# A change to a kernel

A Trainium2 kernel in raw Bass. Each change is traced through the code before it is run; then its result is given, and at the end why.

## The inputs

From the reference program:

~~~python
D_MODEL = 1024
BATCH = 1
SEQ = 256
DEPTH = 2
N_A = DEPTH // 2
N_B = DEPTH - N_A
CONV_W = 3
N_HEADS = 8
HEAD_DIM = D_MODEL // N_HEADS
BLOCK = 256
TOPK = 3
Q_CHUNK = 32
ROT_DIM = HEAD_DIM // 4
ROPE_THETA = 500000.0
MEM_LEN = 256
MEM_HEADS = 4
MEM_HEAD_DIM = D_MODEL // MEM_HEADS
D_FF = ((8 * D_MODEL + 3 * 256 - 1) // (3 * 256)) * 256
EPS = 1e-6
DEPTH_2 = 1
DN_HEADS = 8
DN_HEAD_DIM = 128
DN_WIDTH = DN_HEADS * DN_HEAD_DIM
CONV_K = 5
CHUNK = 64
MLA_HEADS = 8
Q_LORA = 512
KV_LORA = 256
NOPE_DIM = 128
ROPE_DIM = 64
V_DIM = 128
QK_DIM = NOPE_DIM + ROPE_DIM
MLA_WIDTH = MLA_HEADS * V_DIM
ROPE_THETA_2 = 10000.0
Q_BLOCK = 128
N_EXPERTS = 16
CAPACITY_FACTOR = 2
D_EXPERT = 1024
N_BRANCHES = 2
N_MOD = 6
IN_SPLITS = (3 * DN_WIDTH,
             DN_WIDTH,
             2 * DN_HEADS,
             2 * DN_HEADS,
             Q_LORA,
             KV_LORA,
             ROPE_DIM,
             N_BRANCHES * D_MODEL)
N_IN = sum(IN_SPLITS)
def setup_inputs(seed=0):
    out = dict(first_inputs(seed))
    for name, value in second_inputs(seed + 1).items():
        if name != "x":
            out[name + "_2"] = value
    return out
def setup_inputs(seed=0):
    import zlib
    import numpy as np
    out = dict(_drawn_inputs(seed))
    spreads = {}
    factors = {'norm_mem': 8.0,
     'norm_memkv': 8.0,
     'norm_ffn': 3.278,
     'norm_final': 2.714,
     'kv_norm': 8.0,
     'b_mod_2': 4.165,
     'g_mix_2': 5.612,
     'a_log_2': 2.745,
     'dn_o_gain_2': 8.0,
     'q_gain_2': 8.0,
     'w_uq_2': 3.131,
     'kv_gain_2': 8.0,
     'g_ffn_2': 5.005}
    for name, (base, spread) in spreads.items():
        noise = np.random.default_rng([zlib.crc32(name.encode()), seed]).standard_normal(out[name].shape)
        drawn = base * np.exp(spread * noise) if base else spread * noise
        out[name] = __import__('jax').numpy.asarray(drawn.astype(out[name].dtype))
    for name, factor in factors.items():
        out[name] = (out[name] * factor).astype(out[name].dtype)
    return out
~~~

## The kernel

This version passes the check below. Parts that the changes do not touch are left out, as marked.

~~~python
import math
import concourse.bass as bass
import numpy as np
from concourse import mybir
ALU = mybir.AluOpType
ACT = mybir.ActivationFunctionType
F32 = mybir.dt.float32
F32R = mybir.dt.float32r
I32 = mybir.dt.int32
AX_X = mybir.AxisListType.X
P = 128
EPS = 1e-6
# ... lines 13 to 18 left out
D = 1024
KT = D // P
# ... lines 21 to 42 left out
    def do(self, fn, *after):
        self.n += 1
        def run(e):
            for sem, value in after:
                e.wait_ge(sem, value)
            fn(e).then_inc(self.sem, 1)
        self.ops.append(run)
        return (self.sem, self.n)
# ... lines 51 to 59 left out
    def link_but_one(self, ins, last=False):
# ... lines 61 to 64 left out
def build(nc, A, out):
    sbuf_at = {}
    top = [0]
    def place(name, shape, dt, offset=None):
        size = 4 * int(np.prod(shape[1:]))
        if offset is None:
            offset = top[0]
            top[0] += (size + 31) // 32 * 32
        sbuf_at[name] = offset
        return nc.alloc_sbuf_tensor_at(name, list(shape), dt, offset=BASE + offset)
    BASE = (nc.sbuf_base + 63) // 64 * 64
    S = {n: nc.alloc_semaphore(n) for n in (
        "pe_done", "act_done", "dve_done", "pool_done", "sp_done",
        "pe_chain", "act_chain", "dve_chain", "pool_chain",
        "hi_ready", "lo_ready", "chunk_used", "act_evac", "dve_evac")}
# ... lines 80 to 85 left out
    bank = [nc.alloc_psum_tensor(f"bank{b}", [P, BANK], F32) for b in range(8)]
    G = bank[:4]
    X = bank[4:]
# ... lines 89 to 96 left out
    ident = place("ident", [P, P], F32)
    ones = place("ones", [P, P], F32)
    vcol = place("vcol", [P, 256], F32)
    small = place("small", [P, 192], F32)
# ... lines 101 to 109 left out
    F0 = top[0]
# ... lines 111 to 115 left out
        bank = 0
# ... lines 117 to 153 left out
        (dst, src), = parts
# ... lines 155 to 190 left out
    def gemm(n, source, pe_chunk, act_chunk=None, dve_chunk=None, ready=(), act_ready=(),
# ... lines 192 to 199 left out
        st.bank = (b0 + n) % RING
# ... lines 201 to 230 left out
        def runner(split, chunk, waits, sem, evbase, links, chain):
            def run(e):
                def one(c, u):
                    splits(e, c, u, split)
                    if chunk is not None:
                        if isinstance(c, int) and c == 0:
                            for s_, v_ in waits:
                                e.wait_ge(s_, v_)
# ... lines 239 to 242 left out
                if chunk is not None and n >= 2 * RING:
                    for s_, v_ in waits:
                        e.wait_ge(s_, v_)
# ... lines 246 to 290 left out
                        wait_tile(e, k)
                    xs = slice(t * P, (t + 1) * P)
                    w0, w1 = whi[slot][:, k * width:(k + 1) * width], wlo[slot][:, k * width:(k + 1) * width]
                    e.matmul(dst, bh[:, k, xs], w0, start=(k == 0), stop=False)
                    e.matmul(dst, bh[:, k, xs], w1, start=False, stop=False)
                    ins = e.matmul(dst, bl[:, k, xs], w0, start=False, stop=(k == kts - 1))
            return ins
        return chunk
    def copy_fm(dst):
        flat = dst.rearrange("p k t -> p (k t)")
        return lambda e, c, u, ch: e.activation(flat[:, bass.ds(c * BANK, BANK)], G[u][:, :], ACT.Copy)
    def copy_tm(dst, width=256, first=0):
        return lambda e, c, u, ch: e.activation(
            dst[:, :, bass.ds(first + c * width, width)],
            G[u][:, 0:TT * width].rearrange("p (t n) -> p t n", t=TT), ACT.Copy)
    def add_tm(dst, width=256):
        def chunk(e, c, u, ch):
            d = dst[:, :, bass.ds(c * width, width)]
            return e.tensor_tensor(d, d, G[u][:, :].rearrange("p (t n) -> p t n", t=TT), ALU.add)
        return chunk
    VROWS = [("norm_mix", 16), ("norm_mem", 16), ("norm_memkv", 16), ("norm_ffn", 16),
             ("kv_norm", 8), ("conv_w", 24), ("g_mix_2", 8), ("g_ffn_2", 8), ("q_gain_2", 4),
             ("kv_gain_2", 2), ("dn_o_gain_2", 1), ("c_2", 8)]
    vat, r = {}, 0
    for n_, k_ in VROWS:
        vat[n_] = r
# ... lines 317 to 322 stand in the diff
    x_in = nc.alloc_semaphore("x_in")
    pos_in = nc.alloc_semaphore("positions_in")
    pos_i = place("pos_i", [ROPE_2, 2, SEQ], I32, offset=sbuf_at["a_hi"])
    pos_f = place("pos_f", [ROPE_2, 2, SEQ], F32, offset=sbuf_at["a_hi"] + 2048)
    ang = place("ang", [ROPE_2, 8, SEQ], F32, offset=sbuf_at["a_hi"] + 4096)
    def load_x(e):
        e.dma_start(x[:, :, :], A["x"][0].rearrange("(t p) d -> p t d", p=P)).then_inc(x_in, 16)
    act.raw(load_x)
    def load_vectors(e):
        for n_, k_ in VROWS:
            src = A[n_]
            flat = src.rearrange(" ".join("abc"[:len(src.shape)]) + " -> (" + " ".join("abc"[:len(src.shape)]) + ")")
            e.dma_start(vrow[vat[n_]:vat[n_] + k_, 0, :], flat.rearrange("(k p) -> k p", p=P)).then_inc(misc, 16)
# ... lines 336 to 346 stand in the diff
    t_eps = pool.do(lambda e: e.memset(eps[:, 0:1], 128 * EPS), t)
    pool.do(lambda e: e.memset(ident[:, :], 0.0))
    pool.do(lambda e: e.memset(swap1[:, :], 0.0))
    t = pool.do(lambda e: e.memset(swap2[:, :], 0.0))
    t_id = pool.do(lambda e: e.affine_select(out=ident[:, :], in_=ident[:, :], compare_op=ALU.not_equal,
                                             fill=1.0, base=0, pattern=[[-1, P]], channel_multiplier=1), t)
    for sw, n_ in ((swap1, ROT), (swap2, ROPE_2)):
        t = pool.do(lambda e, sw=sw, n_=n_: e.affine_select(
            out=sw[:, :], in_=sw[:, :], compare_op=ALU.not_equal, fill=-1.0, base=-(n_ // 2),
            pattern=[[-1, n_]], channel_multiplier=1), t)
        t = pool.do(lambda e, sw=sw, n_=n_: e.affine_select(
            out=sw[:, :], in_=sw[:, :], compare_op=ALU.not_equal, fill=1.0, base=n_ // 2,
            pattern=[[-1, n_]], channel_multiplier=1), t)
    t_swap = t
    act.raw(lambda e: e.wait_ge(*t_nh))
    for n_ in range(4):
        act.raw(lambda e, n_=n_: e.activation(small[:, 160 + n_:161 + n_], neg_half[:, 0:1], ACT.Copy).then_inc(S["act_evac"], 1))
        act.raw(lambda e, n_=n_: e.activation(small[:, 164 + n_:165 + n_], neg_half[:, 0:1], ACT.Copy).then_inc(S["chunk_used"], 1))
        dve.raw(lambda e, n_=n_: e.memset(small[:, 168 + n_:169 + n_], 0.0).then_inc(S["dve_evac"], 1))
        dve.raw(lambda e, n_=n_: e.memset(small[:, 172 + n_:173 + n_], 0.0).then_inc(S["lo_ready"], 1))
    xfree = {0: None, 1: None, 2: None, 3: None}
    def w5col(w, k):
        return vcol[:, 128 + w * 24 + k:129 + w * 24 + k]
    slot_of = {"n": 0}
    def rstd_rows(src, ready, width, half=None, by_act=False):
        s0 = (slot_of["n"] % 8) * 8
        slot_of["n"] += 1
        ss, rs = small[:, s0:s0 + 2], small[:, s0 + 2:s0 + 4]
        a_ = dve.do(lambda e: e.tensor_tensor_reduce(
            out=xn[:, 0, 0:width], in0=src[:, 0, :], in1=src[:, 0, :], scale=1.0, scalar=0.0,
# ... lines 377 to 380 left out
        if by_act:
            yy = small[:, s0 + 4:s0 + 6]
# ... lines 383 to 390 left out
    def norm_rows(src, ready, half=None, by_act=False):
        rs, t = rstd_rows(src, ready, D, half, by_act)
        t0 = dve.do(lambda e: e.tensor_scalar(xn[:, 0, :], src[:, 0, :], rs[:, 0:1], None, ALU.mult), t)
        t1 = act.do(lambda e: e.activation(xn[:, 1, :], src[:, 1, :], ACT.Copy, scale=rs[:, 1:2]), t)
        return [t0, t1]
    def turn_rows(src, ready):
        toks = []
        for j in range(KT // 2):
            w = list(ready) + [t_id] + ([xfree[j]] if xfree[j] else [])
            for kk in range(2):
                for t_ in range(TT):
                    k = 2 * j + kk
                    tp = pe.do(lambda e, j=j, kk=kk, k=k, t_=t_: e.transpose(
                        X[j][:, kk * SEQ + t_ * P:kk * SEQ + (t_ + 1) * P],
                        src[:, t_, k * P:(k + 1) * P], ident[:, :]), *w)
# ... lines 406 to 408 left out
    def split_features(toks, gain, bias, free, also=(), into=None, behind=None, whole=None):
        tls = []
        to_hi, to_lo = into or (h_hi, h_lo)
        for j in range(KT // 2):
            tp = toks[j]
            if bias is None:
                pair = [(2 * j + kk, X[j][:, kk * SEQ:(kk + 1) * SEQ]) for kk in range(2)]
                for k, xj in pair:
                    th = act.do(lambda e, k=k, xj=xj: e.activation(to_hi[:, k, :], xj, ACT.Copy, scale=gain(k)),
# ... lines 418 to 427 left out
            for kk in range(2):
                k = 2 * j + kk
                if j % 2:
                    te = act.do(lambda e, j=j, kk=kk, k=k, xt=xt: e.activation(
                        xt[:, kk, :], X[j][:, kk * SEQ:(kk + 1) * SEQ], ACT.Identity, bias=bias(k), scale=gain(k)), tp, *also, *war)
                else:
                    te = dve.do(lambda e, j=j, kk=kk, k=k, xt=xt: e.tensor_scalar(
                        xt[:, kk, :], X[j][:, kk * SEQ:(kk + 1) * SEQ], gain(k), bias(k), ALU.mult, ALU.add), tp, *also, *war)
# ... lines 436 to 442 left out
    def norm_to_features(src, ready, gain, bias, free, vector=None, whole=None):
# ... lines 444 to 447 left out
        return split_features(turn_rows(xn, rows), gain, bias, free, whole=whole)
    def attention(heads, kts, scale, score, v, pbuf, ptbuf, ready, causal=None, free=(), vector=None, beside=None):
# ... lines 450 to 459 left out
        def softmax(h, ts):
            b = h % 2
            o = sc0 + b * 16
            mx, nb, den, rd = (small[:, o + 2 * q:o + 2 * q + 2] for q in range(4))
# ... lines 464 to 474 left out
            t = dve.do(lambda e: e.tensor_scalar(nb, mx, -scale, None, ALU.mult), t)
            for t_ in range(TT):
                te = act.do(lambda e, t_=t_: e.activation(
                    p3[:, t_, :], src[:, t_, :], ACT.Exp, bias=nb[:, t_:t_ + 1], scale=scale,
# ... lines 479 to 485 left out
        def turn(h, tp):
            b = h % 2
            w = [tp] + ([xfree[2]] if xfree[2] else []) + [t_id]
            for m in range(2):
                for t_ in range(TT):
                    tok = pe.do(lambda e, m=m, t_=t_, b=b: e.transpose(
                        X[2][:, m * SEQ + t_ * P:m * SEQ + (t_ + 1) * P],
                        pbuf[b][:, t_, m * P:(m + 1) * P], ident[:, :]), *w)
# ... lines 494 to 519 left out
        tp = softmax(0, ts)
# ... lines 521 to 529 left out
                beside[h]()
            tl = values(h, tc)
            tls += [tl] * kts
        tiles_of[tl] = tls
        xfree[0] = xfree[1] = t_soft[heads - 1]
        return tl
    xn_rope = place("xn_rope", [P, KT, SEQ], F32, offset=sbuf_at["xn"])
    qT = place("qT", [P, KT, SEQ], F32, offset=F0)
    kT = place("kT", [P, KT, SEQ], F32, offset=F0 + 8192)
    vv = place("vv", [P, TT, D], F32, offset=F0 + 16384)
    mem = place("mem", [P, TT, D], F32, offset=F0 + 24640)
    pb0 = place("pb0", [P, TT, SEQ], F32, offset=F0 + 32832)
    pb1 = place("pb1", [P, TT, SEQ], F32, offset=F0 + 34880)
    ptb = place("ptb", [P, 2, SEQ], F32, offset=F0 + 38976)
    ht_f = place("ht_f", [P, 2, 2, SEQ], F32, offset=F0 + 38976)
    bc_flat = place("bc_flat", [P, 2 * KT * SEQ], F32, offset=F0)
    bT = bc_flat[:, 0:KT * SEQ].rearrange("p (k t) -> p k t", k=KT)
    cT = bc_flat[:, KT * SEQ:2 * KT * SEQ].rearrange("p (k t) -> p k t", k=KT)
    PADZ = SEQ + CONV1 - 1
    zT = place("zT", [P, KT, PADZ], F32, offset=F0 + 16384)
    causal = place("causal", [P, TT, SEQ], F32, offset=F0 + 36928)
    silu_g = place("silu_g", [P, 2, SEQ], F32, offset=F0)
    prod_g = place("prod_g", [P, 2, SEQ], F32, offset=F0 + 2048)
    KEEP = F0 + 43072
    MW = D // 4
    cw = place("cw", [P, KT, 64], F32, offset=F0 + 41024)
# ... lines 556 to 561 stand in the diff
    MOD_ORDER = (1, 2, 3, 0, 4, 5)
    def mod_load(v_, j):
        n_ = MOD_ORDER.index(v_)
        def load(e):
            if n_:
                e.wait_ge(mod_used, 4 * (n_ - 1) + j + 1)
            e.dma_start(side[j][:, :, :], A["w_mod_2"][0].rearrange("(k p) n -> p k n", p=P)
                        [:, 2 * j:2 * j + 2, v_ * D:(v_ + 1) * D]).then_inc(side_in[j], 16)
        return load
    def modulate(v_, j):
        n_ = MOD_ORDER.index(v_)
        free = list(bank_free[3]) + [t_cw] if j == 0 else []
        def run_pe(e):
            for w in free:
                e.wait_ge(*w)
            e.wait_ge(side_in[j], 16 * (n_ + 1))
            for kk in range(2):
                for c in range(4):
                    ins = e.matmul(G[3][32 * c:32 * c + 32, 0:MW], cw[:, 2 * j + kk, 32 - v_:64 - v_],
                                   side[j][:, kk, c * MW:(c + 1) * MW], start=(j == 0 and kk == 0), stop=(j == 3 and kk == 1))
            ins.then_inc(mod_used, 1)
        pe.raw(run_pe)
        if j == 3:
            done = (mod_used, 4 * n_ + 4)
            if n_ == 0:
                t = dve.do(lambda e: e.tensor_copy(mrow[:, :], G[3][:, 0:MW]), done)
            else:
                t = dve.do(lambda e: e.tensor_tensor(mrow[:, :], mrow[:, :], G[3][:, 0:MW], ALU.add), done, t_mod["row"])
            bank_free[3] = [t]
            t_mod["row"] = t
    t_mod = {}
    mem_in = nc.alloc_semaphore("mem_in")
    def load_mem(e):
        e.dma_start(mem[:, :, :], A["mem"][0].rearrange("(t p) d -> p t d", p=P)).then_inc(mem_in, 16)
    act.raw(load_mem)
    t = pool.do(lambda e: e.memset(causal[:, :, :], 0.0))
    for t_ in range(TT):
        t = pool.do(lambda e, t_=t_: e.affine_select(
            out=causal[:, t_, :], in_=causal[:, t_, :], compare_op=ALU.is_ge, fill=-1e30,
            base=t_ * P, pattern=[[-1, SEQ]], channel_multiplier=1), t)
    t_causal = t
    turned = turn_rows(xn, norm_rows(x, [(x_in, 16)]))
# ... lines 604 to 612 stand in the diff
    t_cw = dve.do(lambda e: e.tensor_copy(cw[:, :, 32:33], csil[:, :].rearrange("p (k a) -> p k a", a=1)), t, t_cw0)
    t = t_swap
    for j in range(2):
        tp_ = pool.do(lambda e, j=j: e.tensor_copy(pos_f[:, j, :], pos_i[:, j, :]), (pos_in, 48))
        t = pool.do(lambda e, j=j: e.tensor_scalar(ang[:, 0, :], pos_f[:, j, :], invf[:, j:j + 1], None, ALU.mult), tp_, t)
        for q, shift in ((0, 0.25), (1, 0.0)):
            t = pool.do(lambda e, s_=shift: e.tensor_scalar(ang[:, 1, :], ang[:, 0, :], 1.0 / TWO_PI, s_, ALU.mult, ALU.add), t)
            t = pool.do(lambda e: e.tensor_scalar(ang[:, 2, :], ang[:, 1, :], ROUND, None, ALU.add), t)
            t = pool.do(lambda e: e.tensor_scalar(ang[:, 1, :], ang[:, 2, :], -ROUND, None, ALU.add), t)
            for part, (a_, b_) in zip((TP1, TP2, TP3), ((0, 2), (2, 3), (3, 2))):
                t = pool.do(lambda e, p_=part, b_=b_: e.tensor_scalar(ang[:, b_, :], ang[:, 1, :], -p_, None, ALU.mult), t)
                t = pool.do(lambda e, a_=a_, b_=b_: e.tensor_tensor(ang[:, b_, :], ang[:, b_, :], ang[:, a_, :], ALU.add), t)
            t = pool.do(lambda e, s_=shift: e.tensor_scalar(ang[:, 3, :], ang[:, 2, :], s_ * TWO_PI, 3.1415925, ALU.add, ALU.min), t)
            t = pool.do(lambda e, j=j, q=q: e.tensor_scalar(ang[:, 4 + 2 * j + q, :], ang[:, 3, :], -3.1415925, None, ALU.max), t)
    t_ang = t
    t_z0 = pool.do(lambda e: e.memset(zT[:, :, 0:CONV1 - 1], 0.0))
    W = A["conv_w_in"][0]
    def copy_bc(first):
        return lambda e, c, u, ch: e.activation(bc_flat[:, (first + c) * BANK:(first + c + 1) * BANK], G[u][:, :], ACT.Copy)
    gemm(4, cols(W), fm_chunk(h_hi, h_lo), act_chunk=copy_bc(0), ready=[th])
    mem_rows = norm_rows(mem, [(mem_in, 16), th], by_act=True)
    gemm(4, cols(W, first=D), fm_chunk(h_hi, h_lo), act_chunk=copy_bc(4))
    t_bc = act_evacs()
    for j, (tab, n_) in enumerate(((rope1, ROT), (rope2, ROPE_2))):
        for q in range(2):
            t_rope = act.do(lambda e, j=j, q=q, tab=tab, n_=n_: e.activation(tab[:, q, :], ang[0:n_, 4 + 2 * j + q, :], ACT.Sin), t_ang)
# ... lines 639 to 665 left out
    gemm(4, cols(A["mem_w_kv"][0]), fm_chunk(*h2), act_chunk=copy_fm(kT), ready=[t_memkv], act_ready=[t_conv_out],
         beside={j: mod_load(1, j) for j in range(4)})
    gemm(4, cols(A["conv_w_out"][0]), tm_chunk(a_hi, a_lo), dve_chunk=add_tm(x), ready=[t_conv_out])
    def mem_attention(l, features, into, key, vector):
        W = A["mem_w_kv"][l]
# ... lines 671 to 677 left out
        gemm(4, cols(A["mem_w_q"][l]), fm_chunk(*into), act_chunk=copy_fm(qT), ready=[tx], act_ready=[tx])
# ... lines 679 to 684 left out
        gemm(4, cols(A["mem_w_o"][l]), tm_chunk(a_hi, a_lo), dve_chunk=add_tm(x), ready=[to])
        for j in range(4):
            sp.raw(mod_load((2, 5)[l], j))
    def ffn(l, prepare=None, between=None):
        tx = norm_to_features(x, [dve_evacs()], lambda k: col("norm_ffn", 8 * l + k), None, [all_used()], vector=(2, 5)[l])
        prepared = prepare() if prepare else None
        W = A["ffn_w_gu"][l].rearrange("(k p) (h n) -> p k h n", p=P, h=2)
# ... lines 692 to 708 left out
        Wd = A["ffn_w_down"][l].rearrange("(c k p) n -> p c k n", p=P, k=2)
# ... lines 710 to 725 left out
    def down(n, source, beside):
# ... lines 727 to 754 left out
        done = {b: (down_bank, 3 * (n0 // 4) + i + 1) for i, b in enumerate(DOWN_BANKS[:3])}
# ... lines 756 to 800 left out
    gemm(4, cols(A["w_kv"]), fm_chunk(h_hi, h_lo), act_chunk=copy_fm(kT), ready=[th], act_ready=[th2])
    t1 = rope_fm(kT, KT, rope1, swap1, ROT, [act_evacs(), th2], xn_rope)
    rows = norm_rows(mem, [(mem_in, 16), t1])
    gemm(4, cols(A["w_kv"], first=D), tm_chunk(h_hi, h_lo), act_chunk=copy_tm(vv))
    t_memkv = split_features(turn_rows(xn, rows), lambda k: col("norm_memkv", 8 + k), None, [all_used()])
    gemm(4, cols(A["moba_w_q"][0]), fm_chunk(*h2), act_chunk=copy_fm(qT), ready=[th2], act_ready=[t_memkv],
# ... lines 807 to 809 left out
    gemm(4, cols(A["mem_w_kv"][1]), fm_chunk(h_hi, h_lo), act_chunk=lambda e, c, u, ch: e.activation(
# ... lines 811 to 815 left out
    gemm(4, cols(A["moba_w_o"][0]), tm_chunk(a_hi, a_lo), dve_chunk=add_tm(x), ready=[to])
# ... lines 817 to 820 left out
    gt = place("gt", [P, 2, D], F32, offset=F0)
    gtb = place("gtb", [P, 2, D], F32, offset=F0 + 24576)
    gfin = place("gfin", [P, D], F32, offset=F0 + 36928)
    mcol = place("mcol", [P, 4, KT], F32, offset=KEEP)
    dtb = place("dtb", [P, 2, 16], F32, offset=KEEP + 128)
    mexp = place("mexp", [P, D], F32, offset=F0 + 8192)
    sel = place("sel", [P, 2, P], F32, offset=F0 + 12288)
    srow = place("srow", [P, 32], F32, offset=F0 + 13312)
    gt_in, gfin_in = nc.alloc_semaphore("gt_in"), nc.alloc_semaphore("gfin_in")
    def load_late(e):
        for w in mem_done:
            e.wait_ge(*w)
        for j, v_ in enumerate((2, 5)):
            e.dma_start(gtb[:, j, :], A["b_mod_2"][:, v_ * D:(v_ + 1) * D].broadcast_to((P, D))).then_inc(gt_in, 16)
        e.dma_start(gfin[:, :], A["norm_final"].rearrange("(a d) -> a d", a=1).broadcast_to((P, D))).then_inc(gfin_in, 16)
        for j, nm in enumerate(("a_log_2", "dt_bias_2")):
            e.dma_start(dtb[:, j, :], A[nm].rearrange("a b c -> a (b c)").broadcast_to((P, 16))).then_inc(gfin_in, 16)
    act.raw(load_late)
    def modulation_prepare():
        after = [all_used(), dve_evacs()]
        row = t_mod["row"]
        t0 = dve.do(lambda e: e.memset(mexp[:, :], 0.0), *after)
        for c in range(4):
            cs = slice(32 * c, 32 * c + 32)
            t1 = dve.do(lambda e, c=c, cs=cs: e.tensor_copy(mexp[cs, c * MW:(c + 1) * MW], mrow[cs, :]), t0, row)
        t = dve.do(lambda e: e.tensor_reduce(srow[:, :], ident[:, :].rearrange("p (c v) -> p v c", c=4), AX_X, ALU.add), t_id, *after)
        for j, v_ in enumerate((2, 5)):
            t2 = dve.do(lambda e, j=j, v_=v_: e.tensor_scalar(sel[:, j, :], ones[:, :], srow[:, v_:v_ + 1], None, ALU.mult), t)
        return row, t1, t2
    def modulation_rows(prepared):
        row, t1, t2 = prepared
        for h in range(2):
            tp = pe.do(lambda e, h=h: e.transpose(X[0][:, h * P:(h + 1) * P], mrow[:, h * P:(h + 1) * P], ident[:, :]), row, xfree[0])
        for j, (v_, gain) in enumerate(((0, None), (1, "g_mix_2"), (3, None), (4, "g_ffn_2"))):
            src = X[0][:, 0:2 * P].rearrange("p (h c v) -> p c h v", h=2, c=4)[:, :, :, v_]
            t = dve.do(lambda e, j=j, v_=v_, src=src: e.tensor_tensor(
                mcol[:, j, :].rearrange("p (c h) -> p c h", h=2), src,
                bcol[:, 8 * v_:8 * v_ + 8].rearrange("p (c h) -> p c h", h=2), ALU.add), tp)
            if gain:
# ... lines 860 to 865 stand in the diff
            for hf in range(2):
                b = 1 + hf
                hs = slice(hf * BANK, (hf + 1) * BANK)
                tp = pe.do(lambda e, j=j, b=b, hs=hs: e.matmul(X[b][:, :], sel[:, j, :], mexp[:, hs], start=True, stop=True),
                           t1, t2, xfree[b])
                xfree[b] = dve.do(lambda e, j=j, b=b, hs=hs: e.tensor_tensor(
                    gt[:, j, hs], gtb[:, j, hs], X[b][:, :], ALU.add), tp, (gt_in, 32))
        return tcol
    tx, tx1, tcol = ffn(1, modulation_prepare, modulation_rows)
    C_Z, C_B, C_CQ, C_CKV, C_KR, C_G = 3072, 4096, 4128, 4640, 4896, 4960
    rs, t = rstd_rows(x, [tx], D, tx1)
    for t_ in range(TT):
        t_x0 = dve.do(lambda e, t_=t_, rs=rs: e.scalar_tensor_tensor(
            out=x[:, t_, :], in0=x[:, t_, :], scalar=rs[:, t_:t_ + 1], in1=gfin[:, :],
            op0=ALU.mult, op1=ALU.mult), t, (gfin_in, 48))
    turned = turn_rows(xn, norm_rows(x, [t_x0]))
    th = split_features(turned, lambda k: mcol[:, 1, k:k + 1], lambda k: mcol[:, 0, k:k + 1], [all_used()], also=[tcol])
    Win = A["w_in_2"][0]
    S0 = sbuf_at["w_mod0"]
    qn = place("qn", [P, 8, SEQ], F32, offset=F0 + 8192)
    kn = place("kn", [P, 8, SEQ], F32, offset=F0 + 16384)
    vm = place("vm", [P, TT, D], F32, offset=F0 + 24576)
    AU = 14 * SEQ * 4
    lat = place("lat", [P, 6, SEQ], F32, offset=A0 + AU)
    krr = place("krr", [ROPE_2, 1, SEQ], F32, offset=A0 + AU + 6144)
    qr = place("qr", [ROPE_2, 8, SEQ], F32, offset=sbuf_at["a_lo"] + AU)
    ab = place("ab", [P, TT, 32], F32, offset=KEEP + 288)
    merged = place("merged", [P, TT, D], F32, offset=F0 + 8192)
    gat = place("gat", [P, TT, D], F32, offset=F0 + 16384)
# ... lines 895 to 897 left out
    o_all = place("o_all", [P, TT, 8, P], F32, offset=F0 + 16384)
    qfs = [place("qf0", [P, 4, SEQ], F32, offset=S0 + 8256), place("qf1", [P, 4, SEQ], F32, offset=F0 + 28672)]
    kfs = [place("kf0", [P, 4, SEQ], F32, offset=S0 + 12352), place("kf1", [P, 4, SEQ], F32, offset=F0 + 24576)]
    vfs = [place("vf0", [P, 4, SEQ], F32, offset=S0 + 16448), place("vf1", [P, 4, SEQ], F32, offset=F0 + 32832)]
    o_early = [place("o_early0", [P, 2, 4, P], F32, offset=S0 + 16448), place("o_early1", [P, 2, 4, P], F32, offset=F0 + 32832)]
# ... lines 903 to 910 left out
    kt_ = place("kt_", [P, TT, 4, P], F32, offset=F0 + 36928)
    Sst = place("Sst", [P, NS, P], F32, offset=F0 + 36928)
# ... lines 913 to 922 left out
    blk = place("blk", [P, P], F32, offset=KEEP + 1056)
    tri = place("tri", [P, 2, P], F32, offset=sbuf_at["rope1"])
    hal = place("hal", [P, 2, P], F32, offset=F0 + 41024)
    id64 = place("id64", [P, CH], F32, offset=KEEP + 800)
    msk = place("msk", [P, 3, 2, CH], F32, offset=sbuf_at["rope1"] + 1024)
    lev = place("lev", [P, 6, CH], F32, offset=sbuf_at["rope1"] + 2560)
    gb = place("gb", [P, 8, TT, 16], F32, offset=F0 + 42048)
    glb = place("glb", [P, 2, 32], F32, offset=KEEP + 544)
# ... lines 931 to 989 left out
        dst = slot[:, 0:KT * 96].rearrange("p (k n) -> p k n", k=KT)
# ... lines 991 to 997 left out
        for t_ in range(TT):
# ... lines 999 to 1011 left out
    for j, (k0, k1) in enumerate(((0, 4), (4, 6))):
# ... lines 1013 to 1049 left out
    gemm(4, cols(A["w_uq_2"][0], width=384), uq_chunk, act_chunk=uq_evac, ready=[t_l], act_ready=[t_l], width=4 * 384)
# ... lines 1051 to 1061 left out
        for t_ in range(TT):
# ... lines 1063 to 1076 left out
    gemm(4, cols(A["w_ukv_2"][0], width=512), ukv_chunk, act_chunk=ukv_evac, width=2 * BANK)
# ... lines 1078 to 1090 left out
    for b in range(2):
        cs = slice(64 * b, 64 * b + 64)
        pool.do(lambda e, b=b, cs=cs: e.memset(blk[cs, cs], 1.0), t)
        pool.do(lambda e, b=b, cs=cs: e.memset(hal[cs, b, :], 1.0), t)
        t2 = pool.do(lambda e, b=b, cs=cs: e.memset(tri[cs, :, cs], 1.0), t)
        pool.do(lambda e, cs=cs: e.affine_select(out=id64[cs, :], in_=id64[cs, :], compare_op=ALU.not_equal,
                                                 fill=1.0, base=0, pattern=[[-1, CH]], channel_multiplier=1), t2)
        pool.do(lambda e, cs=cs: e.affine_select(out=tri[cs, 0, cs], in_=tri[cs, 0, cs], compare_op=ALU.is_ge,
                                                 fill=0.0, base=0, pattern=[[1, CH]], channel_multiplier=-1), t2)
        pool.do(lambda e, cs=cs: e.affine_select(out=tri[cs, 1, cs], in_=tri[cs, 1, cs], compare_op=ALU.is_ge,
                                                 fill=0.0, base=0, pattern=[[-1, CH]], channel_multiplier=1), t2)
# ... lines 1102 to 1106 left out
        for l in range(6):
            sz = 2 ** (l + 1)
            v_ = lev[cs, l, :].rearrange("p (n s) -> p n s", s=sz)
            t3 = pool.do(lambda e, v_=v_, sz=sz: e.affine_select(
                out=v_, in_=v_, compare_op=ALU.is_ge, fill=0.0, base=0,
                pattern=[[-sz, CH // sz], [0, sz]], channel_multiplier=1), t2)
            t3 = pool.do(lambda e, v_=v_, sz=sz: e.affine_select(
                out=v_, in_=v_, compare_op=ALU.is_ge, fill=0.0, base=sz - 1,
# ... lines 1115 to 1133 left out
    t1 = act.do(lambda e: e.activation(s2, s2, ACT.Ln, bias=1.0), t1)
# ... lines 1135 to 1137 left out
    def sig_tm(dst, func, first=0):
# ... lines 1139 to 1143 left out
    for t_ in range(TT):
# ... lines 1145 to 1150 left out
        tp = pe.do(lambda e, b=b: e.matmul(X[0][:, 64 + 32 * b:96 + 32 * b], hal[:, b, :], ggf, start=True, stop=True))
# ... lines 1152 to 1163 left out
    for kind, g_ in enumerate((be, eg)):
# ... lines 1165 to 1169 left out
    def streams(v_, h0):
        return v_.rearrange("p t (d h) -> p t d h", d=2)[:, :, :, h0:h0 + 4]
    def f4(buf, t_):
        return buf[:, t_, :, :]
    def as4(v_):
        return v_.rearrange("p (d h) j -> p d h j", d=2)
# ... lines 1176 to 1179 left out
    class Group:
# ... lines 1181 to 1184 left out
        def setup(self, banks, bfree, *free):
# ... lines 1186 to 1193 left out
            for j in range(4):
                tp = pe.do(lambda e, j=j: e.matmul(B[j][:, :], ones[:, :], sq2[:, 2 * j:2 * j + 2, :].rearrange("p k t -> p (k t)"),
                                                   start=True, stop=True), squares[j], *bfree[j])
                td = act.do(lambda e, j=j: e.activation(sq2[:, 2 * j:2 * j + 2, :].rearrange("p k t -> p (k t)"), B[j][:, :],
                                                        ACT.Ln, scale=(128.0 if j < 2 else 1.0),
                                                        bias=eps[:, 0:1] if j < 2 else eps[:, 1:2]), tp, t_eps)
# ... lines 1200 to 1202 left out
            for j in range(4):
                src = (qf, kf)[j // 2][:, (j % 2) * 2:(j % 2) * 2 + 2, :]
                td = act.do(lambda e, j=j: e.activation(sq2[:, 2 * j:2 * j + 2, :], sq2[:, 2 * j:2 * j + 2, :], ACT.Exp, scale=-0.5), lengths[j])
# ... lines 1206 to 1210 left out
            for n_, (g_, buf) in enumerate(((gc, bsc), (beta, bsc2))):
# ... lines 1212 to 1217 left out
            for n_, buf in enumerate((bsc, bsc2)):
# ... lines 1219 to 1234 left out
            for n_, other in enumerate((kf, qf)):
# ... lines 1236 to 1278 left out
        def inverse(self, *free):
            TT_, T_ready = self.TT, self.T_ready
            def turn_heads(src, dst, *after):
                for t_ in range(TT):
# ... lines 1283 to 1285 left out
                    for h in range(4):
                        tp = pe.do(lambda e, b=b, h=h, t_=t_: e.transpose(
                            G[b][:, h * P:(h + 1) * P], src[:, h, t_ * P:(t_ + 1) * P], ident[:, :]), *w)
# ... lines 1289 to 1358 left out
        def recur(self, *free):
            h0, qf, kf, TT_, IT = self.h0, self.qf, self.kf, self.TT, self.IT
            early = o_early[self.grp]
            bc4 = lambda v_, n=P: v_.rearrange("p (h a) -> p h a", a=1).broadcast_to((n, 4, P))
# ... lines 1363 to 1455 left out
    def mla_out(c):
# ... lines 1457 to 1459 left out
        gemm(1, cols(A["w_o_mla_2"][0], first=c * 256), tm_chunk(a_hi, a_lo), dve_chunk=chunk,
# ... lines 1461 to 1490 left out
    def ga_chunks():
# ... lines 1492 to 1495 left out
        act.do(lambda e: e.activation(small[:, 176:177], eps[:, 0:1], ACT.Sqrt), t_eps)
# ... lines 1497 to 1502 left out
    class OutNorm:
# ... lines 1504 to 1534 left out
        def features(self, j, bk, *free):
            for kk in range(2):
                for t_ in range(TT):
                    tp = pe.do(lambda e, kk=kk, t_=t_: e.transpose(
                        bk[:, kk * SEQ + t_ * P:kk * SEQ + (t_ + 1) * P],
                        self.o[:, t_, 2 * j + kk, :], ident[:, :]), self.ts[j], *free)
# ... lines 1541 to 1545 left out
            th = act.do(lambda e: e.activation(hi, x3, ACT.Copy, scale=gain), tp)
# ... lines 1547 to 1618 left out
    def turn_columns(src, c, bk, *w):
        for kk in range(2):
            for t_ in range(TT):
                tp = pe.do(lambda e, kk=kk, t_=t_: e.transpose(
                    bk[:, kk * SEQ + t_ * P:kk * SEQ + (t_ + 1) * P],
                    src[:, t_, (2 * c + kk) * P:(2 * c + kk + 1) * P], ident[:, :]), *w)
# ... lines 1625 to 1628 left out
        tp = turn_columns(merged, c, X[c], t_in, xfree[c])
# ... lines 1630 to 1636 left out
    for c in range(4):
        gemm(1, cols(A["w_o_dn_2"][0], first=c * 256), dn_chunk(c), dve_chunk=merge(c), dve_links=1,
             dve_ready=[t_gates_z, onorm[1].ts[1]])
        t_merge[c] = dve_evacs()
        if c:
            merged_features(c - 1, t_merge[c - 1])
    merged_features(3, t_merge[3])
    t_merged = t_merge[3]
    tiles_of[feats[-1]] = feats
    E, C = N_EXP, CAP
    NSLOT = 18
    first = st.n + 4
    ring_at = [sbuf_at[f"{n_}{(first + i) % RING}"] for i in range(RING) for n_ in ("w_raw", "w_hi")]
    wexp = [place(f"w_exp{i}", [P, 2, D], F32, offset=at)
            for i, at in enumerate((F0 + 24576, F0 + 32768, A0 + 16384, A0 + 24576, A0 + 32768, S0, S0 + 24576,
                                    S0 + 8192, S0 + 16384, *ring_at, XN))]
    e_in = [nc.alloc_semaphore(f"expert_in{s_}") for s_ in range(NSLOT)]
    def order():
        for x_ in range(E):
            for j in range(4):
                yield "w_gate_2", x_, j
            for j in range(4):
                yield "w_up_2", x_, j
            if x_:
                for j in range(4):
                    yield "w_down_2", x_ - 1, j
        for j in range(4):
            yield "w_down_2", E - 1, j
# ... lines 1665 to 1671 stand in the diff
    rw_in = nc.alloc_semaphore("router_in")
    def early_experts(e):
        for w in t_o:
            e.wait_ge(*w)
        e.dma_start(rw[:, :, :], A["w_router_2"][0].rearrange("(k p) n -> p k n", p=P)).then_inc(rw_in, 16)
        for n_ in range(6):
            load_expert(e, n_)
        e.wait_ge(*t_gated)
        load_expert(e, 6)
    sp.raw(early_experts)
    cE, m8, sm, iot = small[:, 64:80], small[0:E, 80:88], small[:, 88:96].rearrange("p (a t) -> p a t", a=4), small[:, 96:128]
    by_k = lambda v_: mcol[:, v_, :].rearrange("p (k a) -> p k a", a=1).broadcast_to((P, KT, E))
    xr = place("xr", [P, KT, SEQ], F32, offset=A0)
    jx = place("jx", [P, TT, D], F32, offset=A0 + 8192)
    cur = place("cur", [E, 2, SEQ], F32, offset=A0 + 40960)
    mk_ = place("mk_", [E, SEQ], F32, offset=A0 + 43008)
    zr = place("zr", [E, SEQ], F32, offset=A0 + 44032)
    t_z0r = pool.do(lambda e: e.memset(zr[:, :], 0.0), *t_o, pool_last())
    t_i = pool.do(lambda e: e.iota(iot, pattern=[[1, C]], base=1, channel_multiplier=0,
                                   allow_small_or_imprecise_dtypes=True), t_z0r)
    t = pool.do(lambda e: e.tensor_tensor(rwg[:, :, :], rw[:, :, :], by_k(2), ALU.mult), (rw_in, 16), *t_o, t_i)
    t_b = dve.do(lambda e: e.tensor_reduce(aff[:, 0, 0, :], rwg[:, :, :].rearrange("p k n -> p n k"), AX_X, ALU.add), t)
    t_rw = pool.do(lambda e: e.tensor_tensor(rwg[:, :, :], rw[:, :, :], by_k(3), ALU.mult), t_b)
    tp = pe.do(lambda e: e.matmul(X[0][:, 0:E], ones[:, :], aff[:, 0, 0, :], start=True, stop=True), t_b, xfree[0])
    t_cE = dve.do(lambda e: e.tensor_copy(cE, X[0][:, 0:E]), tp)
    xfree[0] = t_cE
    act.do(lambda e: e.activation(small[:, 177:178], neg_half[:, 0:1], ACT.Exp))
# ... lines 1699 to 1708 left out
    ssq = small[:, 128:136].rearrange("p (t c) -> p t c", t=TT)
    t_sq, t_xr, t_log = [], {}, None
    def row_squares(c, t_in):
        for t_ in range(TT):
# ... lines 1713 to 1716 left out
            else:
                t_sq.append(dve.do(lambda e, t_=t_: e.tensor_tensor_reduce(
                    out=jx[:, t_, cs], in0=x[:, t_, cs], in1=x[:, t_, cs], scale=1.0, scalar=0.0,
# ... lines 1720 to 1722 left out
        tp = turn_columns(x, c, X[b], t_in, xfree[b])
# ... lines 1724 to 1726 left out
        for t_ in range(TT):
# ... lines 1728 to 1732 left out
    for c in range(4):
        gemm(1, cols(A["w_out_2"][0], first=c * 256), tm_chunk(h_hi, h_lo), dve_chunk=residual(c), dve_links=1,
# ... lines 1735 to 1745 left out
    rs, rq = small[:, 136:138], small[:, 138:140]
# ... lines 1747 to 1749 left out
    xeT = place("xeT", [P, KT, E * C], F32, offset=F0 + 8192)
    ye = place("ye", [P, E // 4, D], F32, offset=sbuf_at["h_hi"])
    Sa = place("Sa", [P, TT, E * C], F32R, offset=A0)
# ... lines 1753 to 1755 left out
    hx = [place(f"hx{j}", [P, KT * C], F32, offset=A0 + 14336 + 1024 * j) for j in range(2)]
    hT = [place(f"hT{j}", [P, 2, P], F32, offset=F0 + 41024 + 1024 * j) for j in range(2)]
    cap_free = [all_used(), t_x1]
    x_hi, x_lo = (buf[:, :, :].rearrange("p k t -> p (k t)").rearrange("p (t d) -> p t d", t=TT) for buf in (h_hi, h_lo))
    def rows_hi(t_):
        act.do(lambda e: e.activation(x_hi[:, t_, :], x[:, t_, :], ACT.Copy, scale=rs[:, t_:t_ + 1]), t_rs, all_used())
    def rows_lo(t_):
        tn = act.do(lambda e: e.activation(xn[:, t_, :], x[:, t_, :], ACT.Copy, scale=rs[:, t_:t_ + 1]), t_rs)
# ... lines 1764 to 1767 left out
    col3 = lambda v_: v_.rearrange("p (t a) -> p t a", a=1).broadcast_to((P, TT, E))
    a0, a1 = aff[:, 0, :, :], aff[:, 1, :, :]
    for t_ in range(TT):
# ... lines 1771 to 1782 left out
    for t_ in range(TT):
        tp = pe.do(lambda e, t_=t_: e.transpose(X[1][0:E, t_ * P:(t_ + 1) * P], a0[:, t_, :], ident[:, :]), t_aff, xfree[1])
    t = dve.do(lambda e: e.tensor_copy(cur[:, 0, :], X[1][0:E, 0:SEQ]), tp, *cap_free)
    xfree[1] = t
    for r_ in range(C // 8):
        a_, b_ = r_ % 2, (r_ + 1) % 2
        t = dve.do(lambda e, a_=a_: e.max(m8, cur[:, a_, :]), t)
        t = dve.do(lambda e, a_=a_, b_=b_: e.match_replace(cur[:, b_, :], m8, cur[:, a_, :], -1.0), t)
    ps = cur[:, 1, :]
    t = dve.do(lambda e: e.tensor_scalar(mk_[:, :], cur[:, 0, :], 0.0, None, ALU.is_lt), t)
    t = dve.do(lambda e: e.tensor_tensor_scan(ps, mk_[:, :], zr[:, :], 0.0, ALU.add, ALU.add), t, t_z0r)
    t = dve.do(lambda e: e.tensor_tensor(ps, ps, mk_[:, :], ALU.mult), t)
    for t_ in range(TT):
        tp = pe.do(lambda e, t_=t_: e.transpose(X[0][:, t_ * E:(t_ + 1) * E], ps[:, t_ * P:(t_ + 1) * P], ident[0:E, 0:E]), t, xfree[0])
    t = dve.do(lambda e: e.tensor_copy(a1, X[0][:, 0:TT * E].rearrange("p (t n) -> p t n", t=TT)), tp)
    xfree[0] = t
    e4 = lambda buf, t_: buf[:, t_, :].rearrange("p (e c) -> p e c", e=E)
    t_S = {}
    for t_ in range(TT):
        t_S[t_] = dve.do(lambda e, t_=t_: e.tensor_tensor(
            e4(Sa, t_), iot.rearrange("p (a c) -> p a c", a=1).broadcast_to((P, E, C)),
            a1[:, t_, :].rearrange("p (e a) -> p e a", a=1).broadcast_to((P, E, C)), ALU.is_equal), t, t_i, *cap_free)
    for t_ in range(TT):
        t_SG = dve.do(lambda e, t_=t_: e.tensor_tensor(
            e4(SG, t_), e4(Sa, t_).bitcast(F32), a0[:, t_, :].rearrange("p (e a) -> p e a", a=1).broadcast_to((P, E, C)), ALU.mult), t_S[t_])
    xe_at = {}
    for k in range(KT):
# ... lines 1810 to 1819 stand in the diff
    NCH = 12 * E
    e_used, e_silu, e_hid, e_turned, e_hT, e_yea, e_yev, e_gates, e_out = (nc.alloc_semaphore(n_) for n_ in (
        "expert_chunk_used", "expert_silu", "expert_hidden", "expert_turned", "expert_hidden_T",
        "expert_y_act", "expert_y_dve", "gates_turned", "expert_group_out"))
    XG, XD, XT = X[0:2], X[2], X[3]
    chunk_at = {key: n_ for n_, key in enumerate(order())}
    def used(name, x_, j):
        return (e_used, chunk_at[name, x_, j] + 1)
    def sp_experts(e):
        for n_ in range(7, NCH):
            if n_ == 7:
                e.wait_ge(*t_merged)
            elif 9 <= n_ < 17:
                e.wait_ge(S["chunk_used"], RING + first - 4 + (n_ - 9) // 2 + 1)
            elif n_ == 17:
                e.wait_ge(*t_rows[1])
            elif n_ >= NSLOT:
                e.wait_ge(e_used, n_ - NSLOT + 1)
            load_expert(e, n_)
    sp.raw(sp_experts)
    W4 = D // 4
    def pe_experts(e):
        e.wait_ge(*t_SG)
        def chunk(name, x_, j, dst, lhs):
            n_ = chunk_at[name, x_, j]
            if n_ < 4:
                e.wait_ge(*xe_at[2 * j + 1])
            e.wait_ge(e_in[n_ % NSLOT], 16 * (n_ // NSLOT + 1))
            for kk in range(2):
                for c in range(4):
                    ins = e.matmul(dst[32 * c:32 * c + 32, :], lhs(2 * j + kk),
                                   wexp[n_ % NSLOT][:, kk, c * W4:(c + 1) * W4],
                                   start=(j == 0 and kk == 0), stop=(j == 3 and kk == 1))
            ins.then_inc(e_used, 1)
        def gate_up(x_):
            if x_ >= 2:
                e.wait_ge(e_hid, x_ - 1)
            for name, o_ in (("w_gate_2", 0), ("w_up_2", W4)):
                for j in range(4):
                    chunk(name, x_, j, XG[x_ % 2][:, o_:o_ + W4], lambda k: xeT[:, k, x_ * C:(x_ + 1) * C])
        def down(x_):
            e.wait_ge(e_hT, x_ + 1)
            if x_:
                e.wait_ge(e_yea, x_)
                e.wait_ge(e_yev, x_)
            else:
                e.wait_ge(e_gates, 2)
            for j in range(4):
                chunk("w_down_2", x_, j, XD[:, 0:W4], lambda k: hT[x_ % 2][:, k % 2, (k // 2) * C:(k // 2 + 1) * C])
        def turn_hidden(x_):
            e.wait_ge(e_hid, x_ + 1)
            if x_:
                e.wait_ge(e_hT, x_)
# ... lines 1873 to 1879 stand in the diff
                for t_ in range(TT):
                    o_ = (g_ % 2) * SEQ + t_ * P
                    ins = e.transpose((XD, XT)[g_ // 2][:, o_:o_ + P], SG[:, t_, g_ * P:(g_ + 1) * P], ident[:, :])
            ins.then_inc(e_gates, 1)
        def group_out(g_):
            e.wait_ge(e_yea, 4 * g_ + 4)
            e.wait_ge(e_yev, 4 * g_ + 4)
            for t_ in range(TT):
                for hf in range(2):
                    e.matmul(G[2 * t_ + hf][:, :], GT[:, g_, t_ * P:(t_ + 1) * P], ye[:, g_, hf * BANK:(hf + 1) * BANK],
                             start=(g_ == 0), stop=(g_ == E // 4 - 1)).then_inc(e_out, 1)
        for x_ in range(E):
            gate_up(x_)
            if x_ == 0:
                turn_gates()
            else:
                down(x_ - 1)
            turn_hidden(x_)
            if x_ % 4 == 1 and x_ > 4:
                group_out(x_ // 4 - 1)
        down(E - 1)
        group_out(E // 4 - 1)
    pe.raw(pe_experts)
    gf2 = place("gf2b", [P, D], F32, offset=A0)
    g2_in = nc.alloc_semaphore("g_final_in")
    def load_g2(e):
        for w in done_before:
            e.wait_ge(*w)
        e.dma_start(gf2[:, :], A["g_final_2"].rearrange("(a d) -> a d", a=1).broadcast_to((P, D))).then_inc(g2_in, 16)
    act.raw(load_g2)
    def act_experts(e):
# ... lines 1911 to 1917 left out
        def hidden_T(x_):
# ... lines 1919 to 1921 left out
            e.activation(hT[x_ % 2][:, :, :], XT[:, 0:W4].rearrange("p (c q) -> p c q", c=2), ACT.Copy).then_inc(e_hT, 1)
# ... lines 1923 to 1928 left out
        for x_ in range(E):
            silu(x_)
            if x_ == 0:
                e.wait_ge(e_gates, 1)
                for b in range(2):
                    ins = e.activation(GT[:, 2 * b:2 * b + 2, :], (XD, XT)[b][:, :].rearrange("p (g t) -> p g t", g=2), ACT.Copy)
# ... lines 1935 to 1940 left out
    def dve_experts(e):
        for w in done_before:
            e.wait_ge(*w)
        def hidden(x_):
# ... lines 1945 to 1947 left out
            e.tensor_tensor(hx[x_ % 2][:, :], sg[x_ % 2][:, :], XG[x_ % 2][:, W4:2 * W4], ALU.mult).then_inc(e_hid, 1)
# ... lines 1949 to 1954 left out
        for x_ in range(E):
# ... lines 1956 to 1961 left out
    for t_ in range(TT):
# ... lines 1963 to 1968 left out
    for t_ in range(TT):
        dve.do(lambda e, t_=t_, rs=rs: e.scalar_tensor_tensor(
            out=x[:, t_, :], in0=x[:, t_, :], scalar=rs[:, t_:t_ + 1], in1=gf2[:, :],
            op0=ALU.mult, op1=ALU.mult), t, (g2_in, 16))
# ... lines 1973 to 1980 left out
def kernel(**inputs):
# ... lines 1982 to 1984 left out
    arrays, A = {}, {}
    for name, value in list(inputs.items()) + list(constants().items()):
        a = np.ascontiguousarray(value)
        arrays[f"in_{name}_dram"] = a
        A[name] = nc.dram_tensor(f"in_{name}_dram", a.shape, mybir.dt.from_np(a.dtype), kind="ExternalInput").ap()
    out = nc.dram_tensor("out_0_dram", [1, SEQ, D], F32, kind="ExternalOutput").ap()
    build(nc, A, out)
    r = run_bass_kernel_spmd(nc, [arrays], core_ids=[0])
    return r.results[0]["out_0_dram"]
~~~

## The check

Each version is built for the chip and then run in the instruction-level simulator with its race detector on. The run must end, and the outputs must be finite and agree with the reference within bounds. A version can fail by a data race, a semaphore race, a deadlock, NaN or inf, wrong values, a read of memory that it has not written, or a refusal by the build. The simulator fills memory that was never written with NaN and refuses most reads of bytes that still belong to an earlier tile.

## Change 1, to the kernel above

~~~diff
--- before.py
+++ after.py
@@ -317,6 +317,7 @@
         r += k_
     V1 = r
     vrow = place("vrow", [P, 3, P], F32, offset=F0)
+    vpair = place("vpair", [12, 256], F32, offset=F0 + 1536)
     def col(name, k=0):
         return vcol[:, vat[name] + k:vat[name] + k + 1]
     misc = nc.alloc_semaphore("vectors_in")
@@ -336,11 +337,13 @@
         w5 = A["conv_w_2"][0].rearrange("w (k p) -> (w k) p", p=P)
         e.dma_start(vrow[0:CONV2 * 24, 1, :], w5).then_inc(misc, 16)
         e.dma_start(vrow[0:48, 2, :], A["b_mod_2"].rearrange("a (k p) -> (a k) p", p=P)).then_inc(misc, 16)
+        for j, v_ in enumerate((A["b_mod_2"][:, 3 * D:4 * D], A["b_mod_2"][:, 4 * D:5 * D], A["g_ffn_2"])):
+            e.dma_start(vpair[4 * j:4 * j + 4, :], v_.rearrange("a (c n) -> (a c) n", c=4)).then_inc(misc, 16)
         e.dma_start(invf[:, :], A["inv_freq"]).then_inc(pos_in, 16)
         for j, nm in enumerate(("positions", "positions_2")):
             e.dma_start(pos_i[:, j, :], A[nm].broadcast_to((ROPE_2, SEQ))).then_inc(pos_in, 16)
     act.raw(load_vectors)
-    MISC = (misc, 16 * (len(VROWS) + 2))
+    MISC = (misc, 16 * (len(VROWS) + 5))
     t_ones = pool.do(lambda e: e.memset(ones[:, :], 1.0))
     t_nh = pool.do(lambda e: e.memset(neg_half[:, :], -0.5))
     t = pool.do(lambda e: e.memset(eps[:, :], EPS))
@@ -556,6 +559,8 @@
     csil = place("csil", [P, KT], F32, offset=KEEP + 256)
     mrow = place("mrow", [P, MW], F32, offset=KEEP + 288)
     bcol = place("bcol", [P, 48], F32, offset=KEEP + 1312)
+    bpair = place("bpair", [P, 16], F32, offset=KEEP + 1504)
+    xgain, xbias = small[:, 140:148], small[:, 148:156]
     mod_used = nc.alloc_semaphore("mod_used")
     side_in = [nc.alloc_semaphore(f"mod_in{s}") for s in range(RING)]
     t_cw0 = pool.do(lambda e: e.memset(cw[:, :, :], 0.0))
@@ -604,9 +609,15 @@
     first_splits()
     pe.do(lambda e: e.transpose(G[3][:, 0:V1], vrow[0:V1, 0, :], ident[0:V1, 0:V1]), MISC, t_id)
     pe.do(lambda e: e.transpose(G[3][:, 128:128 + 120], vrow[0:120, 1, :], ident[0:120, 0:120]))
-    t = pe.do(lambda e: e.transpose(G[3][:, 248:296], vrow[0:48, 2, :], ident[0:48, 0:48]))
+    pe.do(lambda e: e.transpose(G[3][:, 248:296], vrow[0:48, 2, :], ident[0:48, 0:48]))
+    pairs = vpair[:, :].rearrange("r (p h) -> r h p", h=2)
+    for h in range(2):
+        t = pe.do(lambda e, h=h: e.transpose(G[3][:, 296 + 12 * h:308 + 12 * h], pairs[:, h, :], ident[0:12, 0:12]))
     dve.do(lambda e: e.tensor_copy(vcol[:, 0:V1], G[3][:, 0:V1]), t)
     dve.do(lambda e: e.tensor_copy(bcol[:, :], G[3][:, 248:296]))
+    by_pair = G[3][:, 296:320].rearrange("p (h j c) -> p j c h", h=2, j=3)
+    for j, dst in enumerate((bpair[:, 0:8], bpair[:, 8:16], xgain)):
+        dve.do(lambda e, j=j, dst=dst: e.tensor_copy(dst.rearrange("p (c h) -> p c h", h=2), by_pair[:, j, :, :]))
     t_vcol = dve.do(lambda e: e.tensor_copy(vcol[:, 128:248], G[3][:, 128:248]))
     th = split_features(turned, lambda k: col("norm_mix", k), None, [t_vcol])
     t = act.do(lambda e: e.activation(csil[:, :], vcol[:, vat["c_2"]:vat["c_2"] + KT], ACT.Silu), t_vcol)
@@ -860,6 +871,14 @@
                 t = dve.do(lambda e, j=j, gain=gain: e.scalar_tensor_tensor(
                     out=mcol[:, j, :], in0=mcol[:, j, :], scalar=1.0, in1=vcol[:, vat[gain]:vat[gain] + KT],
                     op0=ALU.add, op1=ALU.mult), t)
+        for h in range(2):
+            tp = pe.do(lambda e, h=h: e.transpose(X[0][:, (2 + h) * P:(3 + h) * P], mrow[:, :].rearrange("p (q h) -> p h q", h=2)[:, h, :],
+                                                  ident[:, :]))
+        pv = X[0][:, 2 * P:4 * P].rearrange("p (h c v) -> p v c h", h=2, c=4)
+        ch2 = lambda v_: v_.rearrange("p (c h) -> p c h", h=2)
+        t = dve.do(lambda e: e.tensor_tensor(ch2(xbias), pv[:, 4, :, :], ch2(bpair[:, 8:16]), ALU.add), tp, t)
+        t = dve.do(lambda e: e.scalar_tensor_tensor(out=xgain, in0=xbias, scalar=1.0, in1=xgain, op0=ALU.add, op1=ALU.mult), t)
+        t = dve.do(lambda e: e.tensor_tensor(ch2(xbias), pv[:, 3, :, :], ch2(bpair[:, 0:8]), ALU.add), t)
         xfree[0] = t
         tcol = t
         for j in range(2):
@@ -1665,7 +1684,7 @@
     def load_expert(e, n_):
         name, x_, j = list(order())[n_]
         e.dma_start(wexp[n_ % NSLOT][:, :, :],
-                    A[name][0][x_].rearrange("(k p) n -> p k n", p=P)[:, 2 * j:2 * j + 2, :]).then_inc(e_in[n_ % NSLOT], 16)
+                    A[name][0][x_][256 * j:256 * j + 256, :].rearrange("(p k) n -> p k n", k=2)).then_inc(e_in[n_ % NSLOT], 16)
     rw = place("rw", [P, KT, N_EXP], F32, offset=KEEP + 128)
     rwg = place("rwg", [P, KT, N_EXP], F32, offset=KEEP + 640)
     aff = place("aff", [P, 2, TT, N_EXP], F32, offset=KEEP + 1152)
@@ -1810,10 +1829,10 @@
         b = k % 4
         for n_, (t_, part) in enumerate((t_, part) for t_ in range(TT) for part in (x_hi, x_lo)):
             tp = pe.do(lambda e, b=b, k=k, t_=t_, part=part, n_=n_: e.matmul(
-                G[b][:, :], part[:, t_, k * P:(k + 1) * P], Sa[:, t_, :],
+                G[b][:, :], part[:, t_, (k // 2) * 256:(k // 2 + 1) * 256].rearrange("p (q h) -> p h q", h=2)[:, k % 2, :], Sa[:, t_, :],
                 start=(n_ == 0), stop=(n_ == 3)), t_S[t_], t_rows[t_], *bank_free[b])
         xe_at[k] = act.do(lambda e, b=b, k=k: e.activation(xeT[:, k, :], G[b][:, :], ACT.Identity,
-                                                           bias=mcol[:, 2, k:k + 1], scale=mcol[:, 3, k:k + 1]), tp, *cap_free)
+                                                           bias=xbias[:, k:k + 1], scale=xgain[:, k:k + 1]), tp, *cap_free)
         bank_free[b] = [xe_at[k]]
     done_before = [(S["pe_done"], pe.n), (S["act_done"], act.n), (S["dve_done"], dve.n), act_evacs(), dve_evacs()]
     act.do(lambda e: e.activation(small[:, 178:179], neg_half[:, 0:1], ACT.Silu))
@@ -1873,7 +1892,7 @@
             else:
                 e.wait_ge(e_gates, 2)
             for c in range(2):
-                ins = e.transpose(XT[:, c * P:(c + 1) * P], hx[x_ % 2][:, c * P:(c + 1) * P], ident[:, :])
+                ins = e.transpose(XT[:, c * P:(c + 1) * P], hx[x_ % 2][:, :].rearrange("p (q h) -> p h q", h=2)[:, c, :], ident[:, :])
             ins.then_inc(e_turned, 1)
         def turn_gates():
             for g_ in range(E // 4):
~~~

### Trace

**Step 1, the hunks.**
- `vpair`: new tile, 12 partitions by 1024 bytes, at F0+1536.
- `load_vectors`: three more DMAs on `misc`; `MISC` grows from +2 to +5.
- `bpair` at KEEP+1504; `xgain` and `xbias` are columns 140:148 and 148:156 of `small`.
- Two more transposes into `G[3][:, 296:320]`, and three DVE copies out.
- `modulation_rows`: two more PE transposes into `X[0][:, 256:512]` and three DVE operations.
- `load_expert`: expert weight rows are taken as `(p k) n`, k=2.
- `xeT`: columns of `x_hi`/`x_lo` picked at stride 2; the activation uses `xbias`/`xgain`.
- `turn_hidden`: columns of `hx` picked at stride 2.

**Step 2, the early load.** `vrow` holds 3·128·4 = 1536 bytes, so `vpair` starts exactly at its end and finishes at F0+2560. The DMAs write rows 0:4, 4:8 and 8:12, which covers all 12. Each adds 16 to `misc`, and three DMAs match `len(VROWS) + 5`. The first transpose waits for the full `MISC`, and the later ones follow it on PE. No partial count is relied on. `bc_flat` later covers these bytes, but its first gemm has `ready=[th]`; `th` needs `t_vcol`, which follows the transposes. The `vpair` reads are therefore over by then.

**Step 3, the small tables.** `pairs` is `r h p`, [12, 128] per h. Each transpose gives [128, 12] at columns 296:308, then 308:320, inside the 512-column bank. Column 12h+4j+c holds vector j at feature 256c+2p+h. The view `p (h j c) -> p j c h` goes into `p (c h)`, so entry 2c+h is that feature: b_mod part 3 in `bpair[:, 0:8]`, part 4 in 8:16, `g_ffn_2` in `xgain`. The first copy waits for `t`, now the last transpose, and the other DVE copies queue behind it. These bank reads start after the transposes end.

**Step 4, bytes of the new tables.** `bcol` is KEEP+1312 plus 192 = KEEP+1504, which `bpair` starts at; it ends at KEEP+1568. `blk` covers KEEP+1056 to KEEP+1568 later, so the area exists. The token before its memsets is in left-out lines. In `small`, the printed users are 64:80, 80:88, 88:96, 96:128, 128:136, 136:140, 160:176 and 176:179, besides the eight rstd slots in 0:64. None meets 140:156. `sc0` is left out, so the softmax columns cannot be checked.

**Step 5, expert contraction order.** For j, kk, partition p, the weight tile now holds row 256j+2p+kk. The `xeT` stationary takes column 256(k//2)+2q+k%2, so with k=2j+kk partition q carries the same feature. Trips: k=0 gives 2q, k=3 gives 256+2q+1, k=7 gives 768+2q+1. For the down product, `hx` row 32c+s, column n is hidden feature 256c+n. The strided transpose with index h gives [q, 32c+s] = feature 256c+2q+h. `down` reads `hT[..., k % 2, (k // 2) * C...]`, with C = 32: half kk, block j. That equals the weight row. The router still uses `rw` in the old order with `mcol`, which still has the old order. Values agree.

**Step 6, bias and gain.** `mrow` row 32c+v, column n, is modulation v at feature 256c+n, since `cw[:, ., 32 - v_:64 - v_]` puts `csil` in column v. The new transposes give [q, 32c+v] for column 2q+h, and `pv` is `p v c h`. The first DVE operation makes scale plus bias from v=4, the second (1+scale)·gain in `xgain`, and the third overwrites `xbias` with v=3. Each has a token to the one before. One PSUM input each is legal for VectorE. The values are right.

**Step 7, who holds bank X[0] at that time?** On PE the order is:
- old transposes h=0, 1 into `X[0][:, 0:256]`, waiting for `row` and `xfree[0]`;
- new transposes h=0, 1 into `X[0][:, 256:512]`, with `ident[:, :]))` closing the call and no token after it.

In `do`, an empty `after` emits no wait. On DVE the mcol operations wait for `tp` of the second old transpose and then read `src = X[0][:, 0:2 * P]...`, for j = 0, 1, 2, 3, with gain operations between.

Does anything make PE stay back until the j=3 read is over? The first new DVE operation has `tp, t`, so it waits for PE; that is the opposite direction. `xfree[0] = t` is set only later and guards the next user. Nothing orders the new PE writes with the four DVE reads. With PE free, the third transpose starts straight after the second, whose completion also releases the first DVE read.

**Step 8, does the column split save it?** The byte ranges 0:1024 and 1024:2048 per partition are disjoint, so no value is overwritten. But both are in one 2 KiB bank and in all four quadrants. The Trainium skill's page "PSUM — Partial Sum Buffer" states that a TensorE write and a VectorE read of the same bank and quadrant at once raise a collision even at disjoint columns, and that guarding must be by bank and quadrant rather than by address. Column separation does not close the suspicion. In step 3, by contrast, all transposes end before the copies, and `turn_rows` takes `xfree[j]` before refilling a bank.

**Step 9, remaining places.** `mrow` is ready for the new transposes, since the older ones waited for `row` on the same in-order queue. `load_expert` keeps the semaphore, slot and size: 128 partitions of 8192 bytes, still 16 per load. `xe_at` waits for `tp`, behind DVE work that far follows `tcol`, so `xbias` is written. `turn_hidden` keeps its waits. No wait cycle is added.

**Step 10, weighing.** The permutation holds together in weights, activations, bias and hidden transposes, and counts match. The fault met first is the unguarded pair in `modulation_rows`: PE writes to X[0] columns 256:512 against DVE reads of X[0] columns 0:256. The left-out `sc0` and the token before `blk` are smaller risks. The remaining doubt is whether the detector judges PSUM by bank or only by bytes; a bank-level judgement means a reported conflict. The forecast is a data race of the bank-conflict kind.

Verdict before the run: it fails with a data race (chance of passing: 42 in 100).

### Result

The version failed with a data race.

~~~text
PsumBankConflict: PSUM bank conflict (core 0): DVE READ(bank4) and the earlier PE WRITE(bank4) both use PSUM bank 4, partitions 0-31, and nothing orders them: the earlier instruction is PE instruction #5945 and engine DVE is only synchronized with PE instructions through #5943.
Prior Instruction I-5747 :  PE Matmult out=[dt.float32@bank4_set+384:[[512, 128], [1, 128]]] in=[dt.float32@ident_69_set:[[128, 128], [1, 128]], dt.float32@mrow_103_set+1:[[256, 128], [2, 128]]] start_tensor_calc=True stop_tensor_calc=True is_transpose=True tile_size=(128, 128) tile_position=(0, 0)  update:S[pe_done]++1
Current Instruction I-15733 : DVE TensorTensor wait:S[pe_done]>=287 out=[dt.float32@mcol_111_set:[[32, 128], [1, 8]]] in=[dt.float32@bank4_set:[[512, 128], [32, 4], [128, 2]], dt.float32@bcol_104_set:[[48, 128], [1, 8]]] op=AluOpType.add  update:S[dve_done]++1
~~~

## Trying a fix

Step 7 found it: PE #5945 writes `bank4_set+384`, the new h=1 transpose, while the j=0 read into `mcol` is synchronized only through #5943. The repair holds both new transposes behind `t`, the last `mcol` token, which covers all four reads; no other printed place shares the slip.

~~~diff
--- before.py
+++ after.py
@@ -874,5 +874,5 @@
         for h in range(2):
             tp = pe.do(lambda e, h=h: e.transpose(X[0][:, (2 + h) * P:(3 + h) * P], mrow[:, :].rearrange("p (q h) -> p h q", h=2)[:, h, :],
-                                                  ident[:, :]))
+                                                  ident[:, :]), t)
         pv = X[0][:, 2 * P:4 * P].rearrange("p (h c v) -> p v c h", h=2, c=4)
         ch2 = lambda v_: v_.rearrange("p (c h) -> p c h", h=2)
~~~

At that line `t` is the j=3 `mcol` operation, so PE writes X[0] again only after every old read, and DVE reads `pv` only after `tp`. The awaited DVE work needs only earlier PE work, so no cycle arises. What remains is likely safe but unprinted: `sc0` against columns 140:156 of `small`, and the token before the `blk` memsets over `bpair`. Neither outweighs the closed conflict. Chance of passing: 85 in 100.

The patched version passed the check.

The run confirms that waiting for `t` removes the reported conflict and makes no deadlock; the patched version was not run on a chip. The patch cures the fault and keeps the whole change, giving up overlap of the new transposes with the `mcol` work. The forecast's "needs only earlier PE work" is too narrow: the gain operations also wait for a DVE token. Its remarks on `sc0` and `blk` rest on left-out lines.

## Why change 1 failed

The deciding rule comes from the message and from the Trainium skill's PSUM page: guard by bank and quadrant, not by address. Before the change, the `mcol` reads waited for the only pair of transposes, and `xfree[0] = t` held back the next user of `X[0]`.

A chip would be exposed too: the skill page measures a TensorE write beside a VectorE read at disjoint columns as `PSUM_COLLISION`, mostly with wrong read data. Whether these two overlap in time on a chip was not run.

The trace in hindsight. The forecast of a bank-conflict race was right. Step 7 decided it, by reading the new calls' empty `after` and seeing that the later wait runs from DVE to PE, the wrong direction; step 8 closed off the column split.

Step 10's doubt, whether PSUM is judged by bank or by bytes, is settled: by bank and partitions. Steps 4 and 10 left `sc0` and the token before `blk` open because those lines are left out; the patched version keeps both, and it passed the check. The value arguments of steps 5 and 6 are likewise borne out by that pass, in the simulator only. Step 6's "One PSUM input each" miscounts: the middle operation reads only `xbias` and `xgain` in SBUF, which breaks no rule.

To carry over. When an access by one engine is added to a PSUM bank and quadrant that another engine also uses, check that a chain of waits orders the two accesses, in either direction, even where the columns are disjoint.
